# A change to a kernel

A Trainium2 kernel in raw Bass. Each change is traced through the code before it is run; then its result is given, and at the end why.

## The inputs

From the reference program:

~~~python
D_MODEL = 2048
BATCH = 1
SEQ = 512
DEPTH = 1
HEAD_DIM = D_MODEL // 16
N_HEADS_MOBA = 6
N_HEADS_FOX = 6
N_HEADS_MEM = 4
W_MOBA = N_HEADS_MOBA * HEAD_DIM
W_FOX = N_HEADS_FOX * HEAD_DIM
W_MEM = N_HEADS_MEM * HEAD_DIM
MIX_WIDTH = W_MOBA + W_FOX + W_MEM
IN_WIDTH = 4 * W_MOBA + 4 * W_FOX + N_HEADS_FOX + 2 * W_MEM
N_MEM = 256
MOBA_BLOCK = 256
MOBA_TOPK = 3
MOBA_Q_CHUNK = 16
FOX_Q_BLOCK = 128
T5_BUCKETS = 32
T5_MAX_DIST = 128
EPS = 1e-6
NEG = -1e30
kernel_name = "hybrid_moba_fox_memory_parallel_heads"
_drawn_inputs = setup_inputs
def setup_inputs(seed: int = 0) -> dict:
    key = jax.random.key(seed)
    ks = jax.random.split(key, 11)
    f32 = jnp.float32
    x = jax.random.normal(ks[0], (BATCH, SEQ, D_MODEL), f32)
    mem = jax.random.normal(ks[1], (BATCH, N_MEM, D_MODEL), f32)
    w_in = jax.random.normal(ks[2], (DEPTH, D_MODEL, IN_WIDTH), f32) * D_MODEL ** -0.5
    b_forget = 2.0 + 0.5 * jax.random.normal(ks[3], (DEPTH, N_HEADS_FOX), f32)
    w_mem_kv = jax.random.normal(ks[4], (DEPTH, D_MODEL, 2 * W_MEM), f32) * D_MODEL ** -0.5
    w_out = jax.random.normal(ks[5], (DEPTH, MIX_WIDTH, D_MODEL), f32) * MIX_WIDTH ** -0.5
    g_pre = 1.0 + 0.1 * jax.random.normal(ks[6], (DEPTH, D_MODEL), f32)
    g_post = 1.0 + 0.1 * jax.random.normal(ks[7], (DEPTH, D_MODEL), f32)
    g_mem = 1.0 + 0.1 * jax.random.normal(ks[8], (DEPTH, D_MODEL), f32)
    rel_bias = 0.5 * jax.random.normal(ks[9], (N_HEADS_MOBA, T5_BUCKETS), f32)
    return {"x": x, "mem": mem, "w_in": w_in, "b_forget": b_forget, "w_mem_kv": w_mem_kv,
            "w_out": w_out, "g_pre": g_pre, "g_post": g_post, "g_mem": g_mem,
            "rel_bias": rel_bias}
def setup_inputs(seed=0):
    import zlib
    import numpy as np
    out = dict(_drawn_inputs(seed))
    spreads = {}
    factors = {'g_mem': 2.897}
    for name, (base, spread) in spreads.items():
        noise = np.random.default_rng([zlib.crc32(name.encode()), seed]).standard_normal(out[name].shape)
        drawn = base * np.exp(spread * noise) if base else spread * noise
        out[name] = jnp.asarray(drawn.astype(out[name].dtype))
    for name, factor in factors.items():
        out[name] = (out[name] * factor).astype(out[name].dtype)
    return out
~~~

## The kernel

This version passes the check below. Parts that the changes do not touch are left out, as marked.

~~~python
import math
from contextlib import ExitStack
import numpy as np
import concourse.bass as bass
from concourse import mybir
F32 = mybir.dt.float32
F32R = mybir.dt.float32r
BF16 = mybir.dt.bfloat16
ALU = mybir.AluOpType
ACTF = mybir.ActivationFunctionType
AX_X = mybir.AxisListType.X
P = 128
D = 2048
S = 512
T2 = S // 2
KT = D // P
KH = KT // 2
QB = S // P
NMEM = 256
MB = NMEM // P
DH = 128
NA, NB, NM = 6, 6, 4
# ... lines 23 to 30 left out
TABLE = 640
# ... lines 32 to 38 left out
STRIPS_MEM = 2 * NM
# ... lines 40 to 46 left out
SUBS = KH // 2
TILES = MB + QB
LAST_TILE = NAB - 1 - KH
TOK_A, TOK_B, TOK_C, TOK_D, TOK_E, TOK_F, TOK_G = range(7)
R11, R21, R22, R12 = range(4)
WHOLE = {TOK_A: 0, TOK_D: 1, TOK_F: 2}
# ... lines 53 to 59 stand in the diff
LOAD_DURING = {1: 2, 2: 3, 3: 4, 4: 5}
SQUARE_DURING = {0: 2, 1: 3, 2: 4, 3: 5}
SCALE_DURING = {1: 2, 2: 3, 3: 4, 4: 5}
TURN_DURING = {3: (1, 0), 4: (1, 1), 5: (2, 0), 6: (2, 1)}
TURNS = 8 * TILES // 2
# ... lines 65 to 123 left out
def build(nc, x, mem, w_in, b_forget, w_mem_kv, w_out, g_pre, g_post, g_mem, rel_bias, buckets, out):
    ctx = ExitStack()
    with ctx:
        base = [(nc.sbuf_base + 31) // 32 * 32]
        def place(name, shape, dt, at=None):
            off = base[0] if at is None else at
            t = nc.alloc_sbuf_tensor_at(name, shape, dt, offset=off)
            if at is None:
                base[0] = off + (4 * int(np.prod(shape[1:])) + 31) // 32 * 32
            return t, off
        tok, tok_at = place("tok", [P, 3, 2, KH, T2], F32R)
# ... lines 135 to 141 left out
        ybuf, _ = place("ybuf", [P, S], F32)
        prob, prob_at = place("prob", [P, 2, S], F32)
        pT, pT_at = place("pT", [P, 2, QB, S], F32R)
# ... lines 145 to 147 left out
        vT, vT_at = place("vT", [P, S], F32)
        _, spare_at = place("spare", [P, T2], F32)
        one_six, _ = place("one_six", [P, T2], F32)
        five, _ = place("five", [P, T2], F32)
        last_two, _ = place("last_two", [P, T2], F32)
        ident, _ = place("ident", [P, P], F32)
        mask, _ = place("mask", [P, P], F32)
        eps, _ = place("eps", [P, 1], F32)
        gains, _ = place("gains", [P, 2, KT], F32)
        gains_neg, _ = place("gains_neg", [P, KT], F32)
        relT, _ = place("relT", [BUCKETS + 1, NA], F32)
        bfor, _ = place("bfor", [NB, 1], F32)
        wf_raw, _ = place("wf_raw", [P, KT, NB], F32)
        wf_sum, _ = place("wf_sum", [P, KH, NB], F32)
        sq, _ = place("sq", [P, 8], F32)
        part, _ = place("part", [P, QB, OCH], F32)
        stat, _ = place("stat", [P, 6, 8], F32)
        negmax, _ = place("negmax", [P, QB], F32)
        rowmax, _ = place("rowmax", [P, QB], F32)
        rowsum, _ = place("rowsum", [P, QB], F32)
        rinv, _ = place("rinv", [P, QB], F32)
        stage, _ = place("stage", [P, 4, D], F32, at=ws_at)
        memT, _ = place("memT", [P, 2, KT, NMEM], F32R, at=tok_hi_at)
        tok_f32, _ = place("tok_f32", [P, 4, KH, T2], F32, at=tok_lo_at)
        pT_mem, _ = place("pT_mem", [P, 2, MB, S], F32R, at=pT_at)
        kmv, kmv_at = place("kmv", [P, 4 * NM, NMEM], F32R, at=pT_at + 4 * 2 * MB * S)
        waste, _ = place("waste", [P, D], BF16, at=kmv_at + 4 * 8 * NMEM)
        waste_mem, _ = place("waste_mem", [P, D], BF16, at=kmv_at + 4 * 12 * NMEM)
        rstd_mem, _ = place("rstd_mem", [P, NMEM], F32, at=sm_at)
        rstd_diag, _ = place("rstd_diag", [P, MB, P], F32, at=sm_at + 4 * NMEM)
        k_mem, _ = place("k_mem", [P, NMEM], F32, at=bias_low_at)
        gain_rows, _ = place("gain_rows", [KT, 2, P], F32, at=bias_low_at + 4 * NMEM)
        ones, _ = place("ones", [P, P], F32, at=bias_low_at + 4 * 2 * NMEM)
        wf, _ = place("wf", [P, 4, KH, 38], F32R, at=vT_at + 4 * NMEM)
        hot, _ = place("hot", [BUCKETS + 1, TABLE], F32, at=tok_at + 4 * 2 * 2 * KH * T2)
        table, _ = place("table", [NA, TABLE], F32, at=prob_at)
        fbuf, _ = place("fbuf", [NB, 4, S], F32, at=sm_at)
        whole_f32, _ = place("whole_f32", [P, 3, 2, KH, T2], F32, at=tok_at)
        first_w = [sums[:, 2], sums[:, 1], sums[:, 0], place("first_w3", [P, PW], F32, at=q_at)[0][:]]
        other_w = [raw[:, 4], raw[:, 5], place("other_w2", [P, PW], F32, at=kv_at)[0][:],
                   place("other_w3", [P, PW], F32, at=sm_at)[0][:]]
        extra, _ = place("extra", [P, 2, PW], F32R, at=raw_at + 4 * 4 * PW)
        out_five, _ = place("out_five", [P, 2, S], F32, at=kv_at + 4 * 2 * S)
        out_six, _ = place("out_six", [P, 2, S], F32, at=vT_at)
        waste_o, _ = place("waste_o", [P, S], BF16, at=sm_at + 4 * PW)
        gpost, _ = place("gpost", [P, D], F32, at=gate_at)
# ... lines 194 to 200 left out
        def token_f32(i):
            return tok_f32[:, LATE[i]] if i in LATE else whole_f32[:, WHOLE[i], 1]
# ... lines 203 to 212 left out
        table_banks = [(c_ps, 0, S), (e_ps, S, TABLE)]
        f_ps = pt_ps[0]
# ... lines 215 to 256 left out
        bank_turned = sem("bank_turned")
        bank_hi = sem("bank_hi")
        bank_taken = sem("bank_taken")
        late_f32 = sem("late_f32")
        late_hi = sem("late_hi")
        late_ready = sem("late_ready")
# ... lines 263 to 270 left out
        table_made = sem("table_made")
        table_copied = sem("table_copied")
        wf_cleared = sem("wf_cleared")
        wf_hi = sem("wf_hi")
        wf_ready = sem("wf_ready")
        f_done = sem("f_done")
        f_low = sem("f_low")
        f_z = sem("f_z")
# ... lines 279 to 370 left out
        def product_done(engine, g, i, b):
            if b == 0:
                engine.wait_ge(half_done, OUT_PRODUCTS.index((g, i)) + 1)
# ... lines 374 to 382 left out
        def _(sp):
            def load_tile(t):
                if t == 4:
                    sp.wait_ge(bank_turned, 8)
# ... lines 387 to 407 left out
            for t in range(STRIPS_MEM):
# ... lines 409 to 414 left out
                if t == 2:
# ... lines 416 to 420 left out
                    sp.dma_start(wf_raw[:], w_in_v[:, :, COL_F:COL_F + NB]).then_inc(forget_landed, 16)
# ... lines 422 to 433 left out
            for p in range(PAIRS):
# ... lines 435 to 438 left out
                if p == NM + 1:
                    sp.wait_ge(f_scan, 1)
                    sp.dma_start(negc_dram, fbuf[:, 1, :]).then_inc(negc_stored, 16)
# ... lines 442 to 447 left out
                if p == 0:
                    sp.wait_ge(table_copied, 2)
                    sp.dma_start(table_dram, table[:]).then_inc(table_stored, 16)
# ... lines 451 to 458 left out
            def load_first(g, j):
# ... lines 460 to 465 left out
                elif j == 2:
                    sp.wait_ge(lo_done, operand(last_pair, TOK_F) + 1)
# ... lines 468 to 470 left out
            def load_other(g, j):
                if g > 0:
                    sp.wait_ge(lo_done, out_operand((g - 1, TOK_F, j)) + 1)
# ... lines 474 to 536 left out
            sp.wait_ge(used, product_end(1, TOK_B))
# ... lines 538 to 541 left out
            sp.wait_ge(used, product_end(1, TOK_C))
# ... lines 543 to 552 left out
        def _(pe):
# ... lines 554 to 559 left out
            def strip(t, between):
                if t >= 2:
                    pe.wait_ge(mem_free, t - 1)
                for half in range(2):
                    pe.wait_ge(lo_done, 2 * t + half + 1)
# ... lines 565 to 570 stand in the diff
                    if half == 0:
                        between()
            def product(p, i):
                bank = {TOK_B: e_ps, TOK_F: e_ps, TOK_D: c_ps}.get(i, d_ps[p % 2])
                if i == TOK_A and p >= 2:
                    second_taken(pe, p - 2)
                if i == TOK_B and p == 0:
                    pe.wait_ge(v_ready, NM)
                if i == TOK_B and p >= 1:
# ... lines 580 to 588 left out
                if p == 0 and i in LATE:
                    pe.wait_ge(late_ready, LATE_ORDER.index(i) + 1)
# ... lines 591 to 597 left out
            def turn_tiles(pair, half):
                for b in range(4 * half, 4 * half + 4):
                    n = 8 * pair + b
                    if b % 4 == 0:
                        for i in range(2):
                            if pair == 0:
                                pe.wait_ge(mem_landed[i][half], 16)
                            else:
                                pe.wait_ge(tile_scaled, 2 * (pair - 1) + i + 1)
                    if pair == 0 and b == 7:
                        pe.wait_ge(bank_taken, 1)
                    if n >= 12:
                        pe.wait_ge(bank_taken, n - 3)
                    for j in range(2):
                        kt = 2 * b + j
# ... lines 613 to 615 left out
                    last.then_inc(bank_turned, 1)
# ... lines 617 to 653 left out
            def turn_probs(head, g):
                if head.memory:
                    blocks = [(qb, kb) for kb in range(MB) for qb in (2 * g, 2 * g + 1)]
                    if head.m == 0:
                        pe.wait_ge(f_z, 1)
# ... lines 659 to 670 left out
            def prob_times_v(head):
                pe.wait_ge(pt_ready, head.pt + (2 if head.memory else 3))
                pe.wait_ge(v_ready, head.v + 1)
                bank = pt_ps[0]
# ... lines 675 to 687 left out
            def make_tables():
                pe.wait_ge(mask_row_ready, 1)
                pe.wait_ge(rel_landed, 32)
                for bank, lo_, hi_ in table_banks:
                    pe.matmul(bank[0:NA, 0:hi_ - lo_], relT[:], hot[:, lo_:hi_], start=True, stop=True
                              ).then_inc(table_made, 1)
# ... lines 694 to 703 left out
            turn_tiles(0, 0)
            turn_tiles(0, 1)
            def spread_rstd():
# ... lines 707 to 720 stand in the diff
                    make_tables()
                if t == NM + 1:
# ... lines 723 to 729 stand in the diff
                for k in range(KH):
                    for h in range(2):
                        last = pe.matmul(f_ps[0:38, cols], wf[:, which, k], halves[h][:, k], start=first and k + h == 0,
                                         stop=final and k == KH - 1 and h == 1, skip_group_check=True)
                return last
# ... lines 735 to 745 stand in the diff
                    return
                if head.memory:
                    if i == 0:
# ... lines 749 to 766 left out
                        turn_probs(head, 2)
                    if i == 4:
                        prob_times_v(head)
# ... lines 770 to 775 stand in the diff
                hi, lo = token_operand(i)
                cols = slice(P * b, P * (b + 1))
                for e in range(2):
                    k = 2 * j + e
                    last = three(bank[b][:], (hi[:, k, cols], lo[:, k, cols]), (w[:, 0, e], w[:, 1, e]),
                                 i in (TOK_A, TOK_B) and k == 0, k == KH - 1)
                return last
            def before_block(g, i, b):
# ... lines 784 to 793 left out
                if i == TOK_B and g == 1:
                    pe.wait_ge(o_gained, result_count(0, TOK_F, b))
# ... lines 796 to 803 left out
            for n, (g, i, j) in enumerate(STEPS):
                bank = {TOK_D: out_c, TOK_B: out_e, TOK_F: out_e}.get(i, out_d[g])
# ... lines 806 to 846 left out
        def _(act):
            def hi(n, dst, src):
                act.activation(dst, src, ACTF.Copy).then_inc(hi_done, 1)
# ... lines 850 to 865 left out
            def hi_out(step):
# ... lines 867 to 876 left out
                if step == STEPS[-1]:
                    act.wait_ge(lo_done, out_operand((g, TOK_F, 1)) + 1)
# ... lines 879 to 891 left out
            def hi_memory(b0, b1):
                for b in range(b0, b1):
                    act.wait_ge(bank_turned, b + 1)
                    for j in range(2):
                        kt = 2 * b + j
                        last = act.activation(memT[:, 0, kt], turn_ps(0, b)[:, T2 * j:T2 * (j + 1)],
                                              ACTF.Copy, scale=gains[:, 0, kt:kt + 1])
                    last.then_inc(bank_hi, 1)
            def take_tokens(pair, half):
                for b in range(4 * half, 4 * half + 4):
                    act.wait_ge(bank_turned, 8 * pair + b + 1)
                    for j in range(2):
                        kt = 2 * b + j
                        k = kt % KH
                        src = turn_ps(pair, b)[:, T2 * j:T2 * (j + 1)]
                        g, g_neg = gains[:, 1, kt:kt + 1], gains_neg[:, kt:kt + 1]
                        if (pair, half) == (1, 0):
                            act.activation(tok[:, WHOLE[TOK_A], 0, k], src, ACTF.Copy, scale=g_neg)
                            last = act.activation(token_f32(TOK_B)[:, k], src, ACTF.Copy, scale=g)
                        elif (pair, half) == (1, 1):
                            act.activation(tok[:, WHOLE[TOK_D], 0, k], src, ACTF.Copy, scale=g)
                            last = act.activation(token_f32(TOK_G)[:, k], src, ACTF.Copy, scale=g)
# ... lines 914 to 927 stand in the diff
                if i in (TOK_A, TOK_B, TOK_C):
                    act.wait_ge(used, operand(p, i) + 1)
                if i == TOK_A:
                    if p > 0:
                        first_taken(act, p - 1, 0)
                    act.activation(c_ps[:, 0:T2], d, ACTF.Copy, scale=-1.0).then_inc(c_seeded, 1)
                if i == TOK_B:
                    if p > 0:
                        act.wait_ge(last_two_ready, p)
                    act.activation(five[:], e_ps[:, 0:T2], ACTF.Copy, scale=-1.0).then_inc(five_taken, 1)
                if i == TOK_C:
                    if p > 0:
                        act.wait_ge(e_less_six, p)
                    act.activation(one_six[:], d, ACTF.Copy).then_inc(six_taken, 1)
            def first_strip(p, i):
                half, bank = (0, c_ps) if i == TOK_D else (1, e_ps)
                cols = slice(T2 * half, T2 * (half + 1))
                act.wait_ge(used, operand(p, i) + 1)
                if p >= NM and (p - NM) % 2:
# ... lines 947 to 949 left out
                    act.activation(vT[:, cols], bank[:, 0:T2], ACTF.Copy).then_inc(v_copied, 1)
# ... lines 951 to 954 left out
                act.activation(q[:, 0, cols], bank[:, 0:T2], ACTF.Copy, scale=SCALE).then_inc(q_hi, 1)
            def second_strip(p, i):
# ... lines 957 to 964 left out
                if p >= NM and (p - NM) % 2 == 0:
                    if late:
                        act.wait_ge(scores_done, ABHead((p - NM) // 2).scores)
                    act.activation(kv[:, cols], src, ACTF.Copy).then_inc(k_hi, 1)
# ... lines 969 to 972 left out
                act.activation(gate[:, cols], src, ACTF.Tanh, scale=0.5).then_inc(gate_tanh, 1)
            def hi_v(count, dst, src):
                act.wait_ge(v_turned, count + 1)
                act.activation(dst, src, ACTF.Copy).then_inc(v_hi, 1)
# ... lines 977 to 994 left out
            def normalise(head, pair):
                act.wait_ge(rinv_ready, 2 * head.hh + pair + 1)
                for qb in (2 * pair, 2 * pair + 1):
# ... lines 998 to 1001 left out
                    act.activation(part_, part_, ACTF.Copy, scale=rinv[:, qb:qb + 1]).then_inc(prob_ready, 1)
# ... lines 1003 to 1021 left out
            for t in range(STRIPS_MEM):
                def hi_next(half):
                    if t + 1 < STRIPS_MEM:
                        hi_mem(2 * (t + 1) + half)
                    else:
                        hi_operand(0, half)
                hi_next(0)
                if 1 <= t <= NM:
# ... lines 1030 to 1035 stand in the diff
                    squares(0)
                    act.wait_ge(mem_squared, 1)
                    root(1, 0, MB)
# ... lines 1039 to 1047 left out
                if t == 5:
                    act.wait_ge(forget_landed, 32)
                    act.wait_ge(wf_cleared, 2)
                    act.activation(wf[:, 0, :, 0:NB], wf_raw[:, 0:KH], ACTF.Copy, scale=-1.0)
# ... lines 1052 to 1066 stand in the diff
                    first_strip(p, i)
                if i == TOK_G and p >= NM:
                    second_strip(p, TOK_G)
# ... lines 1070 to 1076 stand in the diff
                if head is not None and head.memory:
                    if i == 1:
                        exps(head, 0)
# ... lines 1080 to 1114 left out
            for p in range(PAIRS):
                for i in range(PRODUCTS):
# ... lines 1117 to 1122 left out
                    if p == last_pair and i == TOK_E:
                        act.wait_ge(y_landed[TOK_A], 16)
                        hi_y(TOK_A)
                    after_operand(p, i)
            def square(g, i, b):
# ... lines 1128 to 1140 left out
                act.activation(waste_o[:], src, ACTF.Square, accum_out=part[:, s, n:n + 1]).then_inc(part_done, 1)
            def out_taken(g, i):
                if i == TOK_A:
# ... lines 1144 to 1147 left out
                    for b in range(2):
                        product_done(act, g, i, b)
                        act.activation(out_c[b][:], out_d[g][b][:], ACTF.Copy, scale=-1.0).then_inc(out_seeded, 1)
                if i == TOK_B:
# ... lines 1152 to 1155 left out
                    for b in range(2):
                        product_done(act, g, i, b)
                        act.activation(out_five[:, b], out_e[b][:], ACTF.Copy, scale=-1.0).then_inc(out_five_taken, 1)
                if i == TOK_C:
                    if g > 0:
                        act.wait_ge(out_less_six, 2 * g)
                    for b in range(2):
                        product_done(act, g, i, b)
                        act.activation(out_six[:, b], out_d[g][b][:], ACTF.Copy).then_inc(out_six_taken, 1)
# ... lines 1165 to 1208 left out
        def _(dve):
# ... lines 1210 to 1214 left out
            def minus(dst, a_, hi_):
                return dve.tensor_tensor(dst, a_, hi_.bitcast(F32), ALU.subtract)
            def lo_mem(n):
                dve.wait_ge(hi_done, n + 1)
                minus(ring[:, n % RING, 1], raw_tile(n), ring[:, n % RING, 0]).then_inc(lo_done, 1)
            def add_weights(p, i):
                if i not in SUM_OF:
                    return
                s = SUM_OF[i]
                for j in {0: (R21, R22), 1: (R11,), 2: (R11, R21), 3: (R12,)}[s]:
                    m = piece(p, j)
                    dve.wait_ge(raw_landed[m % RAW], 16 * (m // RAW + 1))
                before = 4 * p + s - SUMS
                if before >= 0:
                    dve.wait_ge(lo_done, operand(before // 4, SUM_USER[before % 4]) + 1)
                if s == 1:
                    dve.wait_ge(sum_done, 4 * p + 1)
                elif s == 3:
                    dve.wait_ge(sum_done, 4 * p + 2)
                elif s == 0 and p > 0:
                    dve.wait_ge(sum_done, 4 * p)
                one, two = {0: (raw_tile(piece(p, R21)), raw_tile(piece(p, R22))),
                            1: (sum_tile(p, 0), raw_tile(piece(p, R11))),
                            2: (raw_tile(piece(p, R11)), raw_tile(piece(p, R21))),
                            3: (sum_tile(p, 1), raw_tile(piece(p, R12)))}[s]
                dve.tensor_tensor(sum_tile(p, s), one, two, ALU.add).then_inc(sum_done, 1)
            def lo_operand(p, i):
                n = operand(p, i)
                dve.wait_ge(hi_done, n + 1)
                src = sum_tile(p, SUM_OF[i]) if i in SUM_OF else raw_tile(piece(p, PIECE_OF[i]))
                minus(ring[:, n % RING, 1], src, ring[:, n % RING, 0]).then_inc(lo_done, 1)
            def add_out(step):
# ... lines 1247 to 1249 left out
                if i == TOK_C:
                    dve.wait_ge(lo_done, out_operand((g, TOK_B, j)) + 1)
                    other = first_w[j]
                else:
# ... lines 1254 to 1257 left out
                    else:
                        dve.wait_ge(sum_done, out_sum_count((g, TOK_C, j)))
                        dve.wait_ge(lo_done, out_operand((g, TOK_C if i == TOK_F else TOK_A, j)) + 1)
                sum_ = out_weights(step)
                dve.tensor_tensor(sum_, sum_, other, ALU.add).then_inc(sum_done, 1)
            def lo_out(step):
                dve.wait_ge(hi_done, out_operand(step) + 1)
                slot = out_slot(step)
                minus(slot[:, 1], out_weights(step), slot[:, 0]).then_inc(lo_done, 1)
            def rstd(count, col, meanwhile=lambda: None, n=1):
# ... lines 1268 to 1278 left out
                chain(dve.tensor_scalar(stat[:, 3, c], stat[:, 3, c], -0.5, 1.5, ALU.mult, ALU.add))
                chain(dve.tensor_tensor(stat[:, 4, c], stat[:, 2, c], stat[:, 3, c], ALU.mult))
            def scale_tile(t):
                dve.wait_ge(squares_done, t)
# ... lines 1283 to 1290 stand in the diff
                        last = dve.scalar_tensor_tensor(
                            out=memT[:, 1, kt], in0=turn_ps(0, b)[:, T2 * j:T2 * (j + 1)],
                            scalar=gains[:, 0, kt:kt + 1], in1=memT[:, 0, kt].bitcast(F32),
# ... lines 1294 to 1299 stand in the diff
                        kt = 2 * b + j
                        k = kt % KH
                        src = turn_ps(pair, b)[:, T2 * j:T2 * (j + 1)]
# ... lines 1303 to 1316 stand in the diff
                minus(tok_lo[:, LATE[i]], token_f32(i), tok_hi[:, LATE[i]]).then_inc(late_ready, 1)
            def gated(head):
# ... lines 1319 to 1322 left out
                bank = pt_ps[0]
                dve.scalar_tensor_tensor(out=ybuf[:], in0=bank[:], scalar=0.5, in1=gate[:], op0=ALU.mult,
                                         op1=ALU.mult).then_inc(y_raw, 1)
            def take_product(p, i):
                if i == TOK_C:
                    dve.wait_ge(six_taken, p + 1)
                    dve.wait_ge(five_taken, p + 1)
                    dve.tensor_tensor(e_ps[:, 0:T2], e_ps[:, 0:T2], one_six[:], ALU.subtract).then_inc(e_less_six, 1)
                if i == TOK_E:
                    dve.wait_ge(used, operand(p, i) + 1)
                    dve.tensor_tensor(last_two[:], d_ps[p % 2][:, 0:T2], five[:], ALU.add).then_inc(last_two_ready, 1)
            def first_strip(p, i):
# ... lines 1335 to 1337 left out
                half, bank = (0, c_ps) if i == TOK_D else (1, e_ps)
                cols = slice(T2 * half, T2 * (half + 1))
                dve.wait_ge(q_hi, 2 * head.hh + half + 1)
                dve.scalar_tensor_tensor(out=q[:, 1, cols], in0=bank[:, 0:T2], scalar=SCALE, in1=q[:, 0, cols].bitcast(F32),
                                         op0=ALU.mult, op1=ALU.subtract).then_inc(q_ready, 1)
            def second_strip(p, i):
# ... lines 1344 to 1347 left out
                if p >= NM and (p - NM) % 2 == 0:
# ... lines 1349 to 1351 left out
                    minus(kv[:, low_cols], src, kv[:, cols]).then_inc(k_ready, 1)
# ... lines 1353 to 1358 left out
            def copy_v_mem(t):
# ... lines 1360 to 1362 left out
                dve.tensor_tensor(vT[:, 0:NMEM], d_ps[t % 2][:, 0:NMEM], rstd_mem[:], ALU.mult).then_inc(mem_free, 1)
            def lo_v(count, lo_, src, hi_):
                dve.wait_ge(v_hi, count + 1)
                minus(lo_, src, hi_).then_inc(v_ready, 1)
            def lo_v_mem(m):
                lo_v(m, kmv[:, 2 * NM + 2 * m + 1], v_mem_ps[m % 2][:, 0:NMEM], kmv[:, 2 * NM + 2 * m])
            def row_max(head, i):
# ... lines 1370 to 1378 left out
                if i == 0 and head.forgetting:
                    dve.wait_ge(bias_masked, MASK_PARTS * (head.a - NA + 1))
# ... lines 1381 to 1389 left out
            def invert(head, pair):
                dve.wait_ge(exp_done, head.scores + (pair + 1 if head.memory else 2 * pair + 2))
                two = slice(2 * pair, 2 * pair + 2)
                dve.reciprocal(rinv[:, two], rowsum[:, two]).then_inc(rinv_ready, 1)
            def lo_pt(head, g):
                dve.wait_ge(pt_hi, head.pt + g + 1)
                for src, kbs, qs in turned(g, head.memory):
                    last = minus(turned_p(head.memory)[:, 1, kbs, qs], turned_bank(g, head.memory)[:, src].rearrange(
                        "p (k t) -> p k t", k=kbs.stop - kbs.start), turned_p(head.memory)[:, 0, kbs, qs])
                last.then_inc(pt_ready, 1)
# ... lines 1400 to 1412 stand in the diff
                if 1 <= t <= NM:
                    dve.wait_ge(used, 2 * t)
                    if t > 1:
                        dve.wait_ge(k_taken, t - 1)
                    dve.tensor_tensor(k_mem[:], d_ps[(t - 1) % 2][:, 0:NMEM], rstd_mem[:], ALU.mult
# ... lines 1418 to 1420 left out
                if 1 <= t <= NM:
                    dve.wait_ge(k_hi, t)
# ... lines 1423 to 1438 stand in the diff
                    for half in range(2):
                        dve.wait_ge(mem_landed[1][half], 16)
                    dve.tensor_tensor_reduce(waste_mem[:], stage[:, 1], stage[:, 1], 1.0, 0.0, ALU.mult, ALU.add,
# ... lines 1442 to 1446 left out
                        dve.tensor_scalar(rstd_diag[:, i], ident[:], stat[:, 4, i:i + 1], None, ALU.mult
                                          ).then_inc(diag_ready, 1)
# ... lines 1449 to 1455 stand in the diff
                    dve.wait_ge(wf_hi, 1)
                    dve.wait_ge(wf_cleared, 2)
                    dve.scalar_tensor_tensor(out=wf[:, 0, :, 32:32 + NB], in0=wf_raw[:, 0:KH], scalar=-1.0,
                                             in1=wf[:, 0, :, 0:NB].bitcast(F32), op0=ALU.mult, op1=ALU.subtract)
                    minus(wf[:, 1, :, 32:32 + NB], wf_raw[:, KH:KT], wf[:, 1, :, 0:NB])
# ... lines 1461 to 1478 stand in the diff
                    take_product(p, i)
                if head is not None and not head.memory and p == head.pair_g:
# ... lines 1481 to 1484 left out
            def after_operand(p, i):
                if i == TOK_C:
                    take_product(p, i)
                if i in (TOK_D, TOK_F):
# ... lines 1489 to 1494 stand in the diff
                if p == NM - 1 and i == TOK_G:
                    dve.wait_ge(f_parts, 1)
                    dve.tensor_tensor_scan(fbuf[:, 1], fbuf[:, 3], fbuf[:, 0], 0.0, ALU.add, ALU.add).then_inc(f_scan, 1)
# ... lines 1498 to 1510 left out
                elif head is not None and p == head.pair_g:
# ... lines 1512 to 1514 left out
                    if i == 4:
                        row_max(head, 2)
                        row_max(head, 3)
                        if p == last_pair:
                            lo_y(TOK_A, 1).then_inc(y_ready, 1)
# ... lines 1520 to 1540 left out
            def add_y(i, one, two, op):
                dve.tensor_tensor(token_f32(i), token_f32(one), token_f32(two), op).then_inc(y_sum, 1)
# ... lines 1543 to 1550 left out
            def y_work(n):
                if n == 0:
                    lo_v(last_head.v, kv[:, 3 * S:4 * S], pt_ps[1][:], kv[:, 2 * S:3 * S])
                    lo_y(TOK_D, 3, 0, LAST_TILE)
                    lo_y(TOK_D, 3, LAST_TILE + 1, KH).then_inc(y_ready, 1)
# ... lines 1556 to 1560 left out
                if n == 6:
                    dve.wait_ge(y_landed[TOK_B], 16)
                    dve.wait_ge(y_landed[TOK_E], 16)
                    add_y(TOK_B, TOK_B, TOK_E, ALU.subtract)
                if n == 8:
                    dve.wait_ge(y_landed[TOK_F], 32)
# ... lines 1567 to 1569 left out
                if n == 9:
                    dve.wait_ge(y_sum, 2)
                    lo_y(TOK_B, 5).then_inc(y_ready, 1)
# ... lines 1573 to 1575 left out
                if n == 11:
                    dve.wait_ge(y_sum, 3)
                    lo_y(TOK_C, 6).then_inc(y_ready, 1)
# ... lines 1579 to 1584 left out
                if n == 19:
                    lo_y(TOK_F, 9).then_inc(y_ready, 1)
# ... lines 1587 to 1618 left out
            def finish(m, s, meanwhile):
                dve.wait_ge(part_done, max(n for n, r in enumerate(results) if r[2] == s) + 1)
                dve.tensor_reduce(sq[:, s:s + 1], part[:, s], AX_X, ALU.add).then_inc(ssq_done, 1)
# ... lines 1622 to 1624 left out
                for j in range(OCH):
                    o = result_tile(s, j)
                    dve.wait_ge(o_gained, [r[2:] for r in results].index((s, j)) + 1)
                    dve.scalar_tensor_tensor(out=o, in0=o, scalar=stat[:, 4, s:s + 1], in1=xres[s][:, S * j:S * (j + 1)],
                                             op0=ALU.mult, op1=ALU.add).then_inc(final_done, 1)
# ... lines 1630 to 1649 left out
        def _(pool):
# ... lines 1651 to 1659 left out
                               pattern=[[-1, P]], channel_multiplier=1).then_inc(pool_consts, 1)
            steps = [2]
            def chain(ins):
# ... lines 1663 to 1668 stand in the diff
            pool.tensor_tensor(s2, s2, z, ALU.subtract).then_inc(f_neg, 1)
            chain(pool.tensor_scalar(z, z, 0.0, None, ALU.min))
            pool.wait_ge(f_exp, 1)
            pool.tensor_scalar(p, e, 2.0, None, ALU.add).then_inc(f_den, 1)
# ... lines 1673 to 1681 left out
            pool.tensor_tensor(z, p, z, ALU.subtract).then_inc(f_parts, 1)
            for a in range(NA, NAB):
                pool.wait_ge(bias_landed, 16 * (a + 1))
                pool.tensor_tensor(bias[:, S - P:S], bias[:, S - P:S], mask[:], ALU.add).then_inc(bias_masked, 1)
# ... lines 1686 to 1692 left out
            def add_piece(g, i, j):
# ... lines 1694 to 1696 left out
                elif i == TOK_E:
                    pool.wait_ge(sum_done, out_sum_count((g, TOK_C, j)))
                else:
                    pool.wait_ge(lo_done, out_operand((g, TOK_C, j)) + 1)
                pool.dma_start(as_rows(tile[j]), w_out_piece(g, *OUT_PART[i], j), accum_op=ALU.add).then_inc(added[j], 16)
# ... lines 1702 to 1720 left out
~~~

## The check

Each version is built for the chip and then run in the instruction-level simulator with its race detector on. The run must end, and the outputs must be finite and agree with the reference within bounds. A version can fail by a data race, a semaphore race, a deadlock, NaN or inf, wrong values, a read of memory that it has not written, or a refusal by the build. The simulator fills memory that was never written with NaN and refuses most reads of bytes that still belong to an earlier tile.

## Change 1, to the kernel above

~~~diff
--- before.py
+++ after.py
@@ -53,7 +53,7 @@
 LATE = {TOK_B: 0, TOK_C: 1, TOK_E: 2, TOK_G: 3}
 Y_PART = {TOK_A: (0, 0), TOK_B: (0, 0), TOK_D: (1, 0), TOK_E: (0, 1), TOK_F: (1, 1), TOK_G: (1, 0)}
 Y_ORDER = [TOK_A, TOK_D, TOK_B, TOK_C, TOK_E, TOK_G, TOK_F]
-LATE_ORDER = [TOK_E, TOK_B, TOK_C, TOK_G]
+LATE_ORDER = [TOK_B, TOK_C, TOK_E, TOK_G]
 PIECE_OF = {TOK_A: R11, TOK_D: R12, TOK_G: R22}
 SUM_OF = {TOK_B: 0, TOK_C: 1, TOK_E: 2, TOK_F: 3}
 SUM_USER = [TOK_B, TOK_C, TOK_E, TOK_F]
@@ -565,6 +565,8 @@
                     w = weights(2 * t + half)
                     for k in range(KH):
                         kt = KH * half + k
+                        if t == 0 and k % 2 == 0:
+                            pe.wait_ge(bank_taken, kt // 2 + 1)
                         last = three(d_ps[t % 2][:, 0:NMEM], (w[:, 0, k], w[:, 1, k]), (memT[:, 0, kt], memT[:, 1, kt]),
                                      kt == 0, kt == KT - 1)
                     last.then_inc(used, 1)
@@ -707,14 +709,11 @@
                 pe.wait_ge(diag_ready, MB)
                 pe.matmul(c_ps[:, 0:NMEM], ones[:], rstd_diag[:], start=True, stop=True).then_inc(rstd_spread, 1)
             def between(t):
-                if t == 0:
-                    pe.wait_ge(bank_taken, 8)
                 if t == 1:
                     spread_rstd()
                 if t in TURN_DURING:
                     turn_tiles(*TURN_DURING[t])
             pe.wait_ge(gain_copied, 1)
-            pe.wait_ge(bank_taken, 4)
             for t in range(STRIPS_MEM):
                 strip(t, lambda: between(t))
                 if t == 3:
@@ -723,7 +722,7 @@
                     pe.wait_ge(table_copied, 2)
                 if t > NM:
                     turn_v_mem(t - 1 - NM)
-            pe.wait_ge(bank_taken, TURNS)
+            pe.wait_ge(bank_hi, TURNS)
             pe.wait_ge(wf_ready, 1)
             def forget_gates(which, i, cols, first=False, final=False):
                 halves = token_operand(i)
@@ -735,11 +734,10 @@
             forget_gates(0, TOK_A, slice(0, T2), first=True)
             forget_gates(1, TOK_D, slice(0, T2))
             turn_v_mem(NM - 1)
+            pe.wait_ge(bank_taken, TURNS)
             forget_gates(3, TOK_F, slice(T2, S))
             pe.wait_ge(v_ready, NM - 1)
             pe.matmul(c_ps[:, 0:T2], tok[:, 0, 0, 0, 0:P], tok[:, 0, 0, 0], start=True, stop=True)
-            pe.wait_ge(late_ready, 1)
-            forget_gates(2, TOK_E, slice(T2, S), final=True).then_inc(f_done, 1)
             def attention(p, i):
                 head = head_before(p)
                 if head is None:
@@ -770,6 +768,9 @@
             for p in range(PAIRS):
                 for i in range(PRODUCTS):
                     product(p, i)
+                    if p == 0 and i == TOK_D:
+                        pe.wait_ge(late_ready, LATE_ORDER.index(TOK_E) + 1)
+                        forget_gates(2, TOK_E, slice(T2, S), final=True).then_inc(f_done, 1)
                     attention(p, i)
             def out_passes(g, i, j, b, bank):
                 w = out_slot((g, i, j)).rearrange("p h (e n) -> p h e n", e=2)
@@ -914,14 +915,15 @@
                         elif (pair, half) == (2, 0):
                             last = act.activation(token_f32(TOK_E)[:, k], src, ACTF.Copy, scale=g)
                         else:
-                            last = act.activation(tok[:, WHOLE[TOK_F], 0, k], src, ACTF.Copy, scale=g)
+                            act.activation(tok[:, WHOLE[TOK_F], 0, k], src, ACTF.Copy, scale=g)
+                            last = act.activation(token_f32(TOK_C)[:, k], src, ACTF.Copy, scale=g)
                     last.then_inc(bank_hi, 1)
             def hi_late(i):
-                if i == LATE_ORDER[0]:
+                if i == TOK_B:
                     act.wait_ge(used, MEM_PIECES)
                     act.wait_ge(bank_taken, TURNS)
-                if i == TOK_G:
-                    act.wait_ge(late_f32, 1)
+                else:
+                    act.wait_ge(late_f32, [TOK_E, TOK_C, TOK_G].index(i) + 1)
                 act.activation(tok_hi[:, LATE[i]], token_f32(i), ACTF.Copy).then_inc(late_hi, 1)
             def take_product(p, i):
                 d = d_ps[p % 2][:, 0:T2]
@@ -1030,6 +1032,10 @@
                     act.wait_ge(mem_free, t)
                     act.activation(kmv[:, 2 * (t - 1)], k_mem[:], ACTF.Copy).then_inc(k_hi, 1)
                 hi_next(1)
+                if t == NM + 1:
+                    for i, (bank, lo_, hi_) in enumerate(table_banks):
+                        act.wait_ge(table_made, i + 1)
+                        act.activation(table[:, lo_:hi_], bank[0:NA, 0:hi_ - lo_], ACTF.Copy).then_inc(table_copied, 1)
                 if t == 0:
                     for half in range(2):
                         act.wait_ge(mem_landed[0][half], 16)
@@ -1052,15 +1058,13 @@
                     act.activation(wf[:, 1, :, 0:NB], wf_raw[:, KH:KT], ACTF.Copy)
                     act.activation(wf[:, 2, :, 0:NB], wf_raw[:, 0:KH], ACTF.Copy)
                     act.activation(wf[:, 3, :, 0:NB], wf_sum[:], ACTF.Copy).then_inc(wf_hi, 1)
-            hi_late(TOK_E)
             hi_v_mem(2)
+            hi_late(TOK_B)
             hi_operand(0, 2)
-            hi_late(TOK_B)
             hi_v_mem(3)
             hi_late(TOK_C)
+            hi_late(TOK_E)
             hi_late(TOK_G)
-            act.wait_ge(f_done, 1)
-            act.activation(fbuf[:, 1], f_ps[32:32 + NB, :], ACTF.Copy).then_inc(f_low, 1)
             def before_operand(p, i):
                 take_product(p, i)
                 if i in (TOK_D, TOK_F):
@@ -1070,7 +1074,10 @@
             def after_operand(p, i):
                 if i == TOK_E and p >= NM:
                     second_strip(p, TOK_E)
-                if p == 0 and i == TOK_D:
+                if p == 0 and i == TOK_E:
+                    act.wait_ge(f_done, 1)
+                    act.activation(fbuf[:, 1], f_ps[32:32 + NB, :], ACTF.Copy).then_inc(f_low, 1)
+                if p == 0 and i == TOK_G:
                     act.wait_ge(f_neg, 1)
                     act.activation(fbuf[:, 1], fbuf[:, 2], ACTF.Exp).then_inc(f_exp, 1)
                 head = head_before(p)
@@ -1283,8 +1290,8 @@
                 rstd(t, t)
                 one = stage[:, t % 4]
                 dve.tensor_scalar(one, one, stat[:, 4, t:t + 1], None, ALU.mult).then_inc(tile_scaled, 1)
-            def lo_memory(half):
-                for b in range(4 * half, 4 * half + 4):
+            def lo_memory(b0, b1):
+                for b in range(b0, b1):
                     dve.wait_ge(bank_hi, b + 1)
                     for j in range(2):
                         kt = 2 * b + j
@@ -1294,6 +1301,12 @@
                             op0=ALU.mult, op1=ALU.subtract)
                     last.then_inc(bank_taken, 1)
             def take_tokens(pair, half):
+                if (pair, half) == (2, 1):
+                    dve.wait_ge(bank_hi, TURNS)
+                    dve.tensor_tensor(token_f32(TOK_E), token_f32(TOK_E), token_f32(TOK_C), ALU.subtract
+                                      ).then_inc(late_f32, 1)
+                    minus(tok[:, WHOLE[TOK_F], 1], token_f32(TOK_C), tok[:, WHOLE[TOK_F], 0]).then_inc(bank_taken, 4)
+                    return
                 for b in range(4 * half, 4 * half + 4):
                     dve.wait_ge(bank_hi, 8 * pair + b + 1)
                     for j in range(2):
@@ -1303,14 +1316,11 @@
                         g, g_neg = gains[:, 1, kt:kt + 1], gains_neg[:, kt:kt + 1]
                         def scaled(dst, by, other, op):
                             return dve.scalar_tensor_tensor(out=dst, in0=src, scalar=by, in1=other, op0=ALU.mult, op1=op)
-                        if (pair, half) != (2, 0):
-                            i, by = {(1, 0): (TOK_A, g_neg), (1, 1): (TOK_D, g), (2, 1): (TOK_F, g)}[(pair, half)]
+                        if pair == 1:
+                            i, by = {(1, 0): (TOK_A, g_neg), (1, 1): (TOK_D, g)}[(pair, half)]
                             last = scaled(tok[:, WHOLE[i], 1, k], by, tok[:, WHOLE[i], 0, k].bitcast(F32), ALU.subtract)
                         if (pair, half) == (2, 0):
                             last = scaled(token_f32(TOK_B)[:, k], g_neg, token_f32(TOK_B)[:, k], ALU.add)
-                        if (pair, half) == (2, 1):
-                            scaled(token_f32(TOK_C)[:, k], g, token_f32(TOK_B)[:, k], ALU.add)
-                            last = scaled(token_f32(TOK_E)[:, k], g_neg, token_f32(TOK_E)[:, k], ALU.add)
                     last.then_inc(bank_taken, 1)
             def lo_late(i):
                 dve.wait_ge(late_hi, LATE_ORDER.index(i) + 1)
@@ -1400,13 +1410,22 @@
             dve.memset(relT[BUCKETS:BUCKETS + 1, :], 1.0).then_inc(mask_row_ready, 1)
             dve.wait_ge(gain_turned, 2)
             dve.tensor_copy(gains[:].rearrange("p g k -> p (g k)"), d_ps[0][:, 0:2 * KT]).then_inc(gain_copied, 1)
-            lo_memory(0)
+            lo_memory(0, 2)
             lo_mem(0)
+            lo_memory(2, 4)
             lo_mem(1)
-            lo_memory(1)
+            lo_memory(4, 8)
             dve.wait_ge(gain_copied, 1)
             dve.tensor_scalar(gains_neg[:], gains[:, 1], -1.0, None, ALU.mult).then_inc(gain_negated, 1)
+            def lo_next(t, half):
+                if t + 1 < STRIPS_MEM:
+                    lo_mem(2 * (t + 1) + half)
+                else:
+                    add_weights(0, half + 1)
+                    lo_operand(0, half)
             for t in range(STRIPS_MEM):
+                if t > 0:
+                    lo_next(t, 0)
                 if t == 1:
                     dve.wait_ge(rstd_spread, 1)
                     chain(dve.tensor_copy(rstd_mem[:], c_ps[:, 0:NMEM]))
@@ -1423,16 +1442,9 @@
                     minus(kmv[:, 2 * (t - 1) + 1], k_mem[:], kmv[:, 2 * (t - 1)]).then_inc(k_taken, 1)
                 if t > NM:
                     copy_v_mem(t - 1)
-                for half in range(2):
-                    if t + 1 < STRIPS_MEM:
-                        lo_mem(2 * (t + 1) + half)
-                    else:
-                        add_weights(0, half + 1)
-                        lo_operand(0, half)
-                if t == NM + 1:
-                    for i, (bank, lo_, hi_) in enumerate(table_banks):
-                        dve.wait_ge(table_made, i + 1)
-                        dve.tensor_copy(table[:, lo_:hi_], bank[0:NA, 0:hi_ - lo_]).then_inc(table_copied, 1)
+                if t == 0:
+                    lo_next(t, 0)
+                lo_next(t, 1)
                 if t >= 6:
                     lo_v_mem(t - 6)
                 if t == 0:
@@ -1449,7 +1461,6 @@
                 if t in TURN_DURING:
                     take_tokens(*TURN_DURING[t])
                 if t == 4:
-                    dve.memset(wf[:].bitcast(F32), 0.0).then_inc(wf_cleared, 1)
                     dve.wait_ge(forget_landed, 32)
                     dve.tensor_tensor(wf_sum[:], wf_raw[:, 0:KH], wf_raw[:, KH:KT], ALU.add).then_inc(wf_cleared, 1)
                 if t == 5:
@@ -1461,18 +1472,17 @@
                     minus(wf[:, 2, :, 32:32 + NB], wf_raw[:, 0:KH], wf[:, 2, :, 0:NB])
                     minus(wf[:, 3, :, 32:32 + NB], wf_sum[:], wf[:, 3, :, 0:NB]).then_inc(wf_ready, 1)
             copy_v_mem(STRIPS_MEM - 1)
+            lo_v_mem(2)
             dve.wait_ge(bank_taken, TURNS)
+            dve.tensor_tensor(token_f32(TOK_C), token_f32(TOK_C), token_f32(TOK_B), ALU.add).then_inc(late_f32, 1)
+            lo_late(TOK_B)
+            lo_v_mem(3)
+            lo_operand(0, 2)
+            lo_late(TOK_C)
+            dve.wait_ge(late_f32, 2)
             dve.tensor_tensor(token_f32(TOK_G), token_f32(TOK_G), token_f32(TOK_C), ALU.subtract).then_inc(late_f32, 1)
             lo_late(TOK_E)
-            lo_v_mem(2)
-            lo_operand(0, 2)
-            lo_late(TOK_B)
-            lo_v_mem(3)
-            lo_late(TOK_C)
             lo_late(TOK_G)
-            dve.wait_ge(f_low, 1)
-            dve.scalar_tensor_tensor(out=fbuf[:, 0], in0=f_ps[0:NB, :], scalar=bfor[:, 0:1], in1=fbuf[:, 1],
-                                     op0=ALU.add, op1=ALU.add).then_inc(f_z, 1)
             def before_operand(p, i):
                 head = head_before(p)
                 if i == TOK_E:
@@ -1489,6 +1499,10 @@
                     first_strip(p, i)
                 if p >= NM and i in (TOK_E, TOK_G):
                     second_strip(p, i)
+                if p == 0 and i == TOK_E:
+                    dve.wait_ge(f_low, 1)
+                    dve.scalar_tensor_tensor(out=fbuf[:, 0], in0=f_ps[0:NB, :], scalar=bfor[:, 0:1], in1=fbuf[:, 1],
+                                             op0=ALU.add, op1=ALU.add).then_inc(f_z, 1)
                 if p == 1 and i == TOK_G:
                     dve.wait_ge(f_den, 1)
                     dve.reciprocal(fbuf[:, 3], fbuf[:, 3]).then_inc(f_rec, 1)
@@ -1663,6 +1677,8 @@
                 steps[0] += 1
                 ins.then_inc(f_pool, 1)
                 pool.wait_ge(f_pool, steps[0])
+            pool.wait_ge(table_made, 2)
+            pool.memset(wf[:].bitcast(F32), 0.0).then_inc(wf_cleared, 1)
             z, e, s2, p = fbuf[:, 0], fbuf[:, 1], fbuf[:, 2], fbuf[:, 3]
             pool.wait_ge(f_z, 1)
             chain(pool.tensor_scalar(s2, z, 0.0, 2.0, ALU.min, ALU.mult))
~~~

### Trace

1. The hunks in diff order.
 - `LATE_ORDER` becomes B, C, E, G (indices of `late_hi`, `late_ready`).
 - PE `strip`: per-`kt` waits on `bank_taken` for t = 0. `between` and the lines after `gain_copied` lose the waits on 8 and 4.
 - PE tail: waits on `bank_hi` TURNS, later on `bank_taken` TURNS. The TOK_E forget gate (`f_ps`, `f_done`) moves behind product D of pair 0.
 - ACT: the (2,1) turn writes raw `token_f32(TOK_C)`. `hi_late` waits change. Table copies move to ACT (`c_ps`, `e_ps`, `table`). The tail is reordered. `f_low` moves to operand E and `f_exp` to operand G.
 - DVE: `lo_memory(b0, b1)`. The (2,1) `take_tokens` becomes two wide operations with `bank_taken` +4. `lo_next` is added, the wf memset is removed, the tail is reordered, and `f_z` moves.
 - Pool: the wf memset, behind `table_made` 2.

2. Strip 0 waits. At kt = 0 PE needs `bank_taken` 1, at kt = 8 it needs 5, at kt = 14 it needs 8. DVE issues `lo_memory(0, 2)` (count 2), `lo_mem(0)`, `lo_memory(2, 4)` (4), `lo_mem(1)`, `lo_memory(4, 8)` (8). Half 0 needs `lo_done` 1 and counts 1 to 4; half 1 needs `lo_done` 2 and counts 5 to 8. None of these depends on strip 0, so no cycle appears in the printed lines. Could `d_ps[0]` still hold a turned tile at count 1? The map `turn_ps` is left out. Gains sit in `d_ps[0]` until `gain_copied`, and only b = 7 waits for a reused bank, which fits seven other banks. No fault is shown.

3. Turned banks under the +4. TURNS = 8·6/2 = 24. For n = 20 PE waits for 17, and for n = 23 it waits for 20; both are met by (2,0), which ends at 20. The last four arrive together after `bank_hi` 24, and only waits on TURNS need them. In (2,1) DVE reads no PSUM bank, so `bank_hi` 24 releases the last banks. The gates for A and D need `bank_taken` 12 and 16, already covered by PE's earlier wait for 20. The gate for F stands behind TURNS. This holds.

4. Token algebra in (2,1). Before: C = g·src + B, E = E − g·src. After: ACT puts g·src in C; DVE makes E = E − C with `late_f32` 1, then F's low half = C − hi, with `bank_taken` 24. After `dve.wait_ge(bank_taken, TURNS)`, C = C + B with `late_f32` 2. B came from DVE at counts 17 to 20, so that wait covers it. Results agree so far.

5. `late_f32` and `late_hi`. The list `[TOK_E, TOK_C, TOK_G]` gives 1, 2, 3, the order of DVE's increments. ACT issues B, C, E, G, which matches the new `LATE_ORDER`, so `late_hi` 1 to 4 name the right token. Could ACT block on C? DVE increments to 2 before it waits on `late_hi`, so no.

6. Aliasing in the DVE tail. `tok_f32` is placed `at=tok_lo_at` and indexed `LATE[i]`; `lo_late` runs `minus(tok_lo[:, LATE[i]], token_f32(i), tok_hi[:, LATE[i]])`. The declaration of `tok_lo` is left out, but its address variable and matching index make this an in-place subtraction. So after `lo_late(TOK_C)` the bytes of `token_f32(TOK_C)` hold only the low residual C − hi(C). Which reads of C follow? The order is C += B, `lo_late(TOK_B)`, `lo_v_mem(3)`, `lo_operand(0, 2)`, `lo_late(TOK_C)`, `dve.wait_ge(late_f32, 2)`, then
 `dve.tensor_tensor(token_f32(TOK_G), token_f32(TOK_G), token_f32(TOK_C), ALU.subtract)`.
 The old code made G before any `lo_late`. Now G is computed right behind the instruction that rewrites C.

7. Is that read ordered with the write? `lo_late(TOK_C)` increments `late_ready` (to 2). The wait in front of the G operation is on `late_f32` 2, which C += B raised much earlier; it was already met before `lo_late(TOK_C)` was issued, because that call waited for `late_hi` 2, which depends on it. Nothing waits on `late_ready` in between. So a DVE write and the next DVE read of the same 8 × 256 words per partition have only queue order. The Trainium skill's VectorE page says the DRAIN does not make a same-engine read-after-write safe and that a semaphore is needed. The kernel acts accordingly elsewhere: `chain(...)`, `dve.wait_ge(gain_copied, 1)` before `gains_neg`, and `sum_done` waits in `add_weights`. This is an unordered access pair, present on every schedule.

8. What value would G take if the write did land first? G = T − lo(C) instead of T − C, off by nearly all of C. The operand feeds product G for all pairs, so the outputs would be finite and wrong. That is a second consequence of the same line, seen only at the comparison.

9. Other in-place reads. C += B reads B before `lo_late(TOK_B)` rewrites it; the rewrite also waits for ACT's `late_hi` 1. E was made before its `lo_late`. `lo_late(TOK_G)` waits for `late_hi` 4, which follows `late_f32` 3. Only C is read after its rewrite.

10. Table copies on ACT. They wait on `table_made` 1 and 2; PE makes the tables at t == 3 and waits for `table_copied` 2 at t == NM + 1 = 5, after its strip. ACT reaches the copies after `hi_next(1)` of t = 5, which works on pieces 12 and 13. The ring wait is left out; no printed line makes it depend on PE past that point. PSUM reads by ACT are legal.

11. wf. Pool's memset writes SBUF only, and `wf_cleared` still totals 2 (Pool and DVE); both readers wait for 2, so either increment order is safe. The 4864 bytes start at `vT_at + 1024`, the same place as before.

12. Forget gate. PE raises `f_done` after product D, waiting for `late_ready` 3. ACT waits for it after operand E, DVE's `f_z` follows `f_low`, Pool follows `f_z`, and ACT's `f_neg` wait comes at G. The chain runs forward. `f_ps` is `pt_ps[0]`; `turn_probs` of m = 0 still waits for `f_z`. No cycle is found.

13. Ranking. The first fault is the DVE read of `token_f32(TOK_C)` for G directly behind `lo_late(TOK_C)` with a wait on an older semaphore. It is certain, and the race detector would meet it while the simulation runs, before any output is compared. Wrong values would follow from the same line if the detector passed over same-engine pairs. The forecast is a data race.

Verdict before the run: it fails with a data race (chance of passing: 4 in 100).

### Result

The version failed with a data race.

~~~text
RaceCondition: Single-core race (core 0)
READ(tok_f32_86) without proper synchronization with prior op WRITE(tok_lo_50) which is DVE instruction #125, but this READ is only synchronized with DVE instructions through #121.
Prior Instruction I-10023 : DVE TensorTensor wait:S[late_hi]>=2 out=[dt.float32r@tok_lo_50_set+2048:[[8192, 128], [1, 2048]]] in=[dt.float32@tok_f32_86_set+2048:[[8192, 128], [1, 2048]], dt.float32@tok_hi_51_set+2048:[[8192, 128], [1, 2048]]] op=AluOpType.subtract  update:S[late_ready]++1
Current Instruction I-10025 : DVE TensorTensor wait:S[late_f32]>=2 out=[dt.float32@tok_f32_86_set+6144:[[8192, 128], [1, 2048]]] in=[dt.float32@tok_f32_86_set+6144:[[8192, 128], [1, 2048]], dt.float32@tok_f32_86_set+2048:[[8192, 128], [1, 2048]]] op=AluOpType.subtract  update:S[late_f32]++1
~~~

## Trying a fix

Steps 6 and 7 found it: READ #126 of `tok_f32_86` at +2048 is synchronized through #121, but #125 rewrites those bytes. G must precede `lo_late(TOK_C)`. Likewise `wf[:, 2]`, at `vT_at` +3456 to +4672, overlaps `one_six` and `five`, so here its gate is put ahead of product B.

~~~diff
--- before.py
+++ after.py
@@ -769,5 +769,5 @@
                 for i in range(PRODUCTS):
                     product(p, i)
-                    if p == 0 and i == TOK_D:
+                    if p == 0 and i == TOK_A:
                         pe.wait_ge(late_ready, LATE_ORDER.index(TOK_E) + 1)
                         forget_gates(2, TOK_E, slice(T2, S), final=True).then_inc(f_done, 1)
@@ -1479,7 +1479,7 @@
             lo_v_mem(3)
             lo_operand(0, 2)
-            lo_late(TOK_C)
             dve.wait_ge(late_f32, 2)
             dve.tensor_tensor(token_f32(TOK_G), token_f32(TOK_G), token_f32(TOK_C), ALU.subtract).then_inc(late_f32, 1)
+            lo_late(TOK_C)
             lo_late(TOK_E)
             lo_late(TOK_G)
~~~

G now reads full C after `late_f32` 2, before C's low half replaces it; counts stay 1, 2, 3. The E gate reads `wf[:, 2]` before product B, whose `used` count releases ACT's write of `five`; the write of `one_six` comes later and waits for product C's count. The earlier wait for `late_ready` 3 could deadlock on the left-out ring wait of operand 2, but the old product B already stood behind that operand with only product A done. Other left-out lines remain the risk. Chance of passing: 85 in 100.

The patched version passed the check.

The run confirms that the two hunks together pass; the patched version was not run on a chip. The second hunk, which moves G, cures the race and still leaves G after `lo_operand(0, 2)`; G could also stand right behind C += B, after its `late_f32` wait. No run tested either hunk alone. The first hunk gives up the gate's place behind product D: PE now waits for `late_ready` 3 before product B. "READ #126" is not in the message, which calls the read I-10025. The forecast's ring wait was a guess at left-out lines.

## Why change 1 failed

The rule comes from the message and the Trainium skill's VectorE page: a same-engine read after a write, with no explicit drain between them, needs a wait on a semaphore. Before the change, G was computed ahead of every `lo_late`, so it read the whole C. A chip would be harmed: the code makes G subtract mostly C − hi(C), whatever stale tail remains.

The trace in hindsight. The forecast was right, by the true cause. Steps 6 and 7 decided it, and the message confirms the aliasing that step 6 inferred from a left-out declaration.

One false detail, in step 10: "`hi_next(1)` of t = 5, which works on pieces 12 and 13"; `hi_mem(2 * (t + 1) + half)` gives 13 only, 12 being `hi_next(0)`.

Steps 11 and 12 missed that the later gate reads `wf[:, 2]` after `five` and `one_six` may be written over it; no run showed that fault. A wait for `lo_late(TOK_C)` in front of G would order the pair and still give step 8's wrong G (not run), so G had to move. Step 2 rested on the left-out `turn_ps`, step 10 on a left-out ring wait.

To carry over. When a change reorders in-place high/low splits, check that each other read of those bytes precedes the split, or waits for it and wants the residual. When a read is moved later, check which buffers aliased on its operand are written in between.
